# A change to a kernel

A Trainium2 kernel in Tile for eight cores. Each change is traced through the code before it is run; then its result is given, and at the end why.

## The inputs

From the reference program:

~~~python
D_MODEL = 1024
BATCH = 1
SEQ = 512
DEPTH = 1
CHUNK = 64
GDN_HEADS = 4
GDN_DK = 128
GDN_DV = 128
CONV_W = 4
GLA_HEADS = 4
GLA_DK = 64
GLA_DV = 128
GLA_RANK = 16
GLA_NORMALIZER = 16.0
HGRN_HEADS = 4
HGRN_EXPAND = 128
HGRN_DV = 128
LB_FLOOR = 1e-30
N_EXPERTS = 16
N_GROUPS = 4
EXPERTS_PER_GROUP = N_EXPERTS // N_GROUPS
TOP_K = 2
D_FF = 256
ALPHA = (2.0 * DEPTH) ** 0.25
BETA = (8.0 * DEPTH) ** -0.25
LN_EPS = 1e-5
RMS_EPS = 1e-6
GDN_QK = GDN_HEADS * GDN_DK
GDN_V = GDN_HEADS * GDN_DV
GLA_QK = GLA_HEADS * GLA_DK
GLA_V = GLA_HEADS * GLA_DV
HGRN_QK = HGRN_HEADS * HGRN_EXPAND
HGRN_V = HGRN_HEADS * HGRN_DV
SPLIT_SIZES = (GDN_QK, GDN_QK, GDN_V, GDN_HEADS, GDN_HEADS, GDN_V,
               GLA_QK, GLA_QK, GLA_V, GLA_RANK, GLA_V,
               HGRN_QK, HGRN_QK, HGRN_V, HGRN_V,
               D_MODEL, D_MODEL, D_MODEL)
SPLIT_POINTS = tuple(int(v) for v in np.cumsum(SPLIT_SIZES)[:-1])
IN_WIDTH = int(sum(SPLIT_SIZES))
~~~

The reference program's inputs, by name, type and shape, before any split over the cores:

~~~text
x: bfloat16 [1, 512, 1024]
ln0_g: bfloat16 [1024]
ln0_b: bfloat16 [1024]
w_in: bfloat16 [1, 1024, 8728]
gdn_conv: bfloat16 [1, 4, 1536]
gdn_a_log: bfloat16 [1, 4]
gdn_dt_bias: bfloat16 [1, 4]
gdn_norm: bfloat16 [1, 128]
gla_w2: bfloat16 [1, 16, 256]
gla_b2: bfloat16 [1, 256]
gla_norm: bfloat16 [1, 128]
hgrn_lb_logits: bfloat16 [1, 512]
hgrn_norm: bfloat16 [1, 128]
w_br_a: bfloat16 [1, 512, 1024]
w_br_b: bfloat16 [1, 512, 1024]
w_br_c: bfloat16 [1, 512, 1024]
w_out: bfloat16 [1, 1024, 1024]
ln1_g: bfloat16 [1, 1024]
ln1_b: bfloat16 [1, 1024]
w_router: bfloat16 [1024, 16]
router_bias: bfloat16 [16]
w_gate: bfloat16 [1, 16, 1024, 256]
w_up: bfloat16 [1, 16, 1024, 256]
w_down: bfloat16 [1, 16, 256, 1024]
ln2_g: bfloat16 [1, 1024]
ln2_b: bfloat16 [1, 1024]
~~~

## The kernel

This version passes the check below. Parts that the changes do not touch are left out, as marked.

~~~python
from contextlib import contextmanager
import numpy as np
import ml_dtypes
import concourse.bass as bass
from concourse import mybir
from concourse.libnrt import PhysicalAddress, get_dma_mask_from_physical, logical_to_physical_core_id
BF = mybir.dt.bfloat16
F32 = mybir.dt.float32
ACTF = mybir.ActivationFunctionType
OP = mybir.AluOpType
AX = mybir.AxisListType
ALL = ("core_a", "core_b", "hbm")
G8 = [list(range(8))]
ALPHA = 2.0 ** 0.25
LN_EPS = 1e-5
RMS_EPS = 1e-6
LB_FLOOR = 1e-30
DIAG_CLAMP = 38.0
A_Q, A_K, A_V, A_BETA, A_DT, A_G = 0, 512, 1024, 1536, 1540, 1544
B_Q, B_K, B_V, B_LR, B_G = 2056, 2312, 2568, 3080, 3096
C_Q, C_F, C_I, C_G, M_A = 3608, 4120, 4632, 5144, 5656
def input_shard_spec():
    return {"x": (None, ALL, None), "w_gate": (None, ALL, None, None),
            "w_up": (None, ALL, None, None), "w_down": (None, ALL, None, None)}
def _bf(a):
    return np.asarray(a, dtype=np.float32).astype(ml_dtypes.bfloat16)
# ... lines 27 to 43 left out
def kernel(tc, ins, outs):
    nc = tc.nc
    sp = nc.sync
# ... lines 47 to 49 left out
    def enter(c):
        ctx.append(c)
        return c.__enter__()
    P = enter(tc.sbuf_pool(name="sb", bufs=1))
    psum = {}
    pools = [P]
    def sb(shape, dt, name, tag=None):
        return pools[-1].tile(shape, dt, name=name, tag=tag or name)
    def pg(shape, name, dt=F32):
        return psum["g"].tile(shape, dt, name=name, tag="g")
    def pp(shape, name, dt=F32):
        return psum["p"].tile(shape, dt, name=name, tag="p")
    def pq(shape, name, dt=F32):
        return psum["q"].tile(shape, dt, name=name, tag="q")
    @contextmanager
    def scratch(name, g, p, q):
        with tc.sbuf_pool(name="sb" + name, bufs=1) as own, tc.psum_pool(name="pg" + name, bufs=g) as g_, \
                tc.psum_pool(name="pp" + name, bufs=p) as p_, tc.psum_pool(name="pq" + name, bufs=q) as q_:
            pools.append(own)
            psum.update(g=g_, p=p_, q=q_)
            yield
            pools.pop()
    V, S_, T, GP = nc.vector, nc.scalar, nc.tensor, nc.gpsimd
    NOSYNC = mybir.DependencyInfo(mybir.DependencyClass.NoSync, mybir.DependencyReason.DATA)
    SYNC = mybir.DependencyInfo(mybir.DependencyClass.Sync, mybir.DependencyReason.DATA)
    phases = [[] for _ in range(8)]
    heads = {}
    def restart():
        for n in range(8):
            phases[n] = []
        heads.clear()
    def act(out, in_, func, bias=0.0, scale=1.0, ph=1, **kw):
        r = S_.activation(out, in_, func, bias=bias, scale=scale, **kw)
        if ph in heads:
            tc.add_manual_dep(r.ins, heads[ph], NOSYNC, reason="act table order")
        elif ph:
            for n in phases[ph - 1]:
                tc.add_manual_dep(r.ins, n, NOSYNC, reason="act table order")
        phases[ph].append(r.ins.name)
        return r
    def table(name, ph):
        r = S_.preload_act_table_set(name)
        if ph:
            for n in phases[ph - 1]:
                tc.add_manual_dep(r.ins, n, NOSYNC, reason="act table order")
        phases[ph].append(r.ins.name)
        heads[ph] = r.ins.name
    NM = 8
# ... lines 98 to 102 left out
    triu_d = nc.inline_tensor(np.concatenate([np.triu(np.ones((128, 128))), comb], axis=1).astype(np.float32), name="triu")
# ... lines 104 to 108 left out
    S_.dma_start(out=xs[:], in_=ins["x"][0])
    identb_t = sb([128, 128], BF, "identb")
    identb = identb_t[:]
    S_.dma_start(out=identb, in_=id_d[:])
# ... lines 113 to 115 left out
        S_.dma_start(out=ln0g[:], in_=ins["ln0_g"].rearrange("(k p) -> p k", p=128))
        S_.dma_start(out=ln0b[:], in_=ins["ln0_b"].rearrange("(k p) -> p k", p=128))
# ... lines 118 to 120 left out
    sp.dma_start(out=W1[:], in_=w[:, :, bass.ds(off1, 128)])
    masks = sb([128, NM * 128 + 256], BF, "masks")
    triu = sb([128, 256], F32, "triu")
    def M(n):
        return masks[:, n * 128:(n + 1) * 128]
    maskS, m8T, m8, off16, off32, off64, off128, d16 = [M(n) for n in range(NM)]
    selr = masks[:, NM * 128:].rearrange("p (t o) -> p t o", t=4)
    def bc4(m, n=4):
        return m.unsqueeze(1).to_broadcast([128, n, 128])
    snd = sb([128, 6, 512], BF, "snd")
    with tc.psum_pool(name="ppL", bufs=1) as pl:
# ... lines 132 to 134 left out
        ps_wm = pl.tile([128, 512], F32, name="ps_wm", tag="w")
# ... lines 136 to 143 left out
        epsa = sb([128, 1], F32, "epsa")
# ... lines 145 to 147 left out
        def bnstats(x_t, n, name):
            st = sb([64, 2, 6], F32, name + "st")
            for u in range(2):
                V.bn_stats(st[:, u, :], x_t[:, u * 512:(u + 1) * 512])
            mv = sb([64, 2], F32, name + "mv")
            V.bn_aggr(mv[:], st[:])
            return mv
# ... lines 155 to 166 left out
        hTm = P.tile([128, 8, 64], BF, name="hTm", tag="hTm")
# ... lines 168 to 175 left out
        def after_h(r):
            tc.add_manual_dep(r.ins, hTm_w.ins.name, SYNC, reason="exchange first")
            return r
# ... lines 179 to 218 left out
    def arm_gdn():
        h = pid % 4
        restart()
        W = sb([128, 8, 898], BF, "Wg")
        L_AQ, L_AV, L_AG, L_M, L_BD = 0, 128, 256, 384, 896
# ... lines 224 to 226 left out
        def ldw(loc, off, n):
            return sp.dma_start(out=W[:, :, loc:loc + n], in_=w[:, :, off])
# ... lines 229 to 248 left out
        def proj(ps, loc, ks_, wt_=W):
            for k in ks_:
                T.matmul(ps[:], wt_[:, k, loc:loc + 128], hT[:, :, k, :], start=k == 0, stop=k == 7)
# ... lines 252 to 269 left out
        def fill(n):
            for _ in range(n):
                next(fillers, None)
        def dwk(u):
            for k in range(4):
                V.tensor_scalar(dw[:, u, k, :], identb, cwf[:, u, k:k + 1], None, OP.mult)
        def convm(u):
            ps_cv = pg([128, 4, 128], "ps_cv%d" % u)
            for c in range(4):
                for k in range(4):
                    T.matmul(ps_cv[:, c, :], xs_[u][:, c * 128 + k:c * 128 + k + 128], dw[:, u, k, :], start=k == 0, stop=k == 3)
            return ps_cv
        def silu2(u, ps_cv):
            th = sb([128, 4, 128], F32, "th%d" % u)
            act(th[:], ps_cv[:], ACTF.Tanh, scale=0.5)
            V.scalar_tensor_tensor(kq2[:, 4 * u:4 * u + 4, :] if u < 2 else v2[:], th[:], 1.0, ps_cv[:], OP.add, OP.mult)
        def bk(t_):
            return t_.unsqueeze(2).to_broadcast([128, 4, 128])
        with tc.manual_schedule(engines={mybir.EngineType.PE, mybir.EngineType.DVE, mybir.EngineType.Activation, mybir.EngineType.Pool}):
# ... lines 289 to 299 left out
            def bdm(hk):
                for k in range(4 * hk, 4 * hk + 4):
                    for r in range(8):
                        T.matmul(ps_bd[64 * (r % 2):64 * (r % 2) + 64, r // 2, :], hT[:, r, k, :], W[:, k, L_BD:L_BD + 2],
                                 start=k == 0 and r < 2, stop=k == 7, skip_group_check=True)
# ... lines 305 to 355 left out
            cv_q = convm(1)
            ps_v = pp([128, 512], "ps_v")
            proj(ps_v, L_AV, range(8))
            dd = dg
            for c in range(4):
                V.tensor_scalar(dd[:, c, :], ps_row[:, c * 128:(c + 1) * 128], cum[:, c:c + 1], 0.0, OP.subtract, OP.min)
            dec = sb([128, 4, 128], BF, "dec")
            act(dec[:], dd[:], ACTF.Exp)
# ... lines 364 to 372 left out
            def transp4(src, pt):
                for c in range(4):
                    T.transpose(pt[:, c, :], src[:, c, :], identb)
                return pt
# ... lines 377 to 381 left out
            pt_knb = transp4(knb, pg([128, 4, 128], "pt_knb", BF))
            S_.copy(knT[:], pt_kn[:])
            dec8 = sb([128, 4, 128], BF, "dec8")
            V.tensor_tensor(dec[:], dec[:], bc4(maskS), OP.mult)
# ... lines 386 to 391 left out
            def hal(name, tag=None):
                return [sb([128, 2, 128], BF, name + str(u), (tag or name) + str(u))[:] for u in range(2)]
            def mmh(name, *terms):
                ps = pg([128, 2, 128], name)
                for c in range(2):
                    for i, (l, r) in enumerate(terms):
                        lt = l if l is identb else l[:, c, :]
                        rt = r if r is identb else r[:, c, :]
                        T.matmul(ps[:, c, :], lt, rt, start=i == 0, stop=i == len(terms) - 1)
                return ps
            idb2 = identb.unsqueeze(1).to_broadcast([128, 2, 128])
            Pm, PT, PTI, P2, P2T, IP4 = [hal(n) for n in ("Pm", "PT", "PTI", "P2", "P2T", "IP4")]
            X = [hal("X%d" % l, "X%d_" % (l % 2)) for l in range(4)]
            XT = [hal("XT%d" % l, "XT%d_" % (l % 2)) for l in range(5)]
            YT = hal("YT")
            Yl = [hal("Yl%d" % l, "Yl%d_" % (l % 2)) for l in range(4)]
            NT = sb([128, 4, 128], BF, "NT")
# ... lines 409 to 413 left out
            xv = xs_[2]
            S_.copy(xv[:, 3:515], ps_v[:])
            fill(1)
            for u in range(2):
                pt_ = pg([128, 2, 128], "pt_P%d" % u, BF)
                for c in range(2):
                    T.transpose(pt_[:, c, :], PT[u][:, c, :], identb)
                S_.copy(Pm[u], pt_[:])
                GP.tensor_tensor(PTI[u], PT[u], idb2, OP.add)
            fill(1)
            noff, noff_t = [], []
            for l, m in enumerate((off16, off32, off64, off128)):
# ... lines 426 to 428 left out
                if l == 0:
                    GP.tensor_tensor(t_[:], NT[:], bc4(m), OP.mult)
            for u in range(2):
                p1 = mmh("ps_p2", (PT[u], Pm[u]))
                p2 = mmh("ps_p2t", (Pm[u], PT[u]))
                S_.copy(P2[u], p1[:])
                V.tensor_copy(P2T[u], p2[:])
            dwk(2)
# ... lines 437 to 439 left out
            for u in range(2):
                p2 = mmh("ps_p4", (P2T[u], P2[u]), (identb, identb))
                p1 = mmh("ps_yt", (P2[u], PT[u]), (identb, P2T[u]))
                S_.copy(IP4[u], p2[:])
                V.tensor_tensor(YT[u], p1[:], PTI[u], OP.add)
            cv_v = convm(2)
# ... lines 446 to 448 left out
            for u in range(2):
                p1 = mmh("ps_x", (YT[u], IP4[u]))
                p2 = mmh("ps_xt", (IP4[u], YT[u]))
                S_.copy(X[0][u], p1[:])
                V.tensor_copy(XT[0][u], p2[:])
            fill(2)
            GP.tensor_tensor(ss[:, 4:8], ss[:, 4:8], nhalf[:, 4:8], OP.pow)
            for l, m in enumerate((off32, off64, off128)):
                GP.tensor_tensor(noff_t[l + 1][:], NT[:], bc4(m), OP.mult)
            decI = sb([128, 4, 128], BF, "decI")
            atT = sb([128, 4, 128], BF, "atT")
            qnT = sb([128, 4, 128], BF, "qnT")
            qiT = sb([128, 4, 128], BF, "qiT")
            for l in range(4):
                if l == 2:
                    pt_qn = transp4(qn, pp([128, 4, 128], "pt_qn", BF))
                    ps_Q = pp([128, 4, 128], "ps_Q")
                for u in range(2):
                    py = mmh("ps_yl%d" % l, (noff[l][u], X[l][u]))
                    (S_.copy if u == 0 else V.tensor_copy)(Yl[l][u], py[:])
                if l == 0:
                    th2 = sb([128, 4, 128], F32, "th2")
                    act(th2[:], cv_v[:], ACTF.Tanh, scale=0.5)
                if l == 2:
                    S_.copy(qnT[:], pt_qn[:])
                fill(3 if l == 1 else 2)
                if l < 3:
                    for u in range(2):
                        p1 = mmh("ps_xn%d" % l, (XT[l][u], Yl[l][u]), (identb, X[l][u]))
                        S_.copy(X[l + 1][u], p1[:])
                for u in range(2):
                    p2 = mmh("ps_xtn%d" % l, (Yl[l][u], XT[l][u]))
                    V.tensor_tensor(XT[l + 1][u], p2[:], XT[l][u], OP.add)
                if l == 0:
                    V.tensor_scalar(ss[:, 4:8], ss[:, 4:8], 128.0 ** -0.5, None, OP.mult)
                    for c in range(4):
                        V.tensor_scalar(qn[:, c, :], kq2[:, 4 + c, :], ss[:, 4 + c:5 + c], None, OP.mult)
                    GP.tensor_tensor(decI[:], dec[:], bc4(identb), OP.add)
                    V.tensor_scalar(sc[:, 0, :], beta[:], 0.5, None, OP.mult)
                    V.scalar_tensor_tensor(sc[:, 2, :], sc[:, 1, :], -1.0, ecum[:], OP.mult, OP.mult)
                    V.tensor_tensor(sc[:, 3, :], ss[:, 0:4], ektl[:], OP.mult)
                    GP.tensor_tensor(kbe, kq2[:, 0:4, :], bk(sc[:, 2, :]), OP.mult)
                    GP.tensor_tensor(ks, kq2[:, 0:4, :], bk(sc[:, 3, :]), OP.mult)
                if l == 1:
                    V.scalar_tensor_tensor(v2[:], th2[:], 1.0, cv_v[:], OP.add, OP.mult)
# ... lines 494 to 507 left out
            MT = sb([128, 4, 128], BF, "MT")
            GT = sb([128, 4, 128], BF, "GT")
            Sg = sb([128, 4, 128], BF, "Sg")
            def w_(c):
                T.matmul(ps_w[:, c, :], XTf[c], kbe[:, c, :], start=True, stop=True)
            def u_(c):
                T.matmul(ps_u[:, c, :], XTf[c], vb[:, c, :], start=True, stop=True)
# ... lines 515 to 521 left out
            fill(1)
            S_.copy(wt[:, 1:4, :], ps_w[:, 1:4, :])
            V.tensor_copy(ut[:, 0:2, :], ps_u[:, 0:2, :])
            V.tensor_copy(ut[:, 2:4, :], ps_u[:, 2:4, :])
# ... lines 526 to 532 left out
            for c in (1, 2):
                V.scalar_tensor_tensor(MT[:, c, :], identf[:], elast[:, c:c + 1], ps_M[:, c - 1, :], OP.mult, OP.subtract)
            ps_G = pg([128, 4, 128], "ps_G")
            for c in (1, 2, 3):
                T.matmul(ps_G[:, c, :], wt[:, c, :], atT[:, c, :], start=True, stop=True)
            ps_oA = pp([128, 4, 128], "ps_oA")
            fill(1)
            def o_(c):
                T.matmul(ps_oA[:, c, :], ut[:, c, :], atT[:, c, :], start=True, stop=c == 0)
                if c:
                    T.matmul(ps_oA[:, c, :], Sg[:, c, :], GT[:, c, :], start=False, stop=True)
            def Sc_(c):
                ps_Sc = pg([128, 128], "ps_S%d" % c)
                T.matmul(ps_Sc[:], ks[:, c, :], ut[:, c, :], start=True, stop=False)
                T.matmul(ps_Sc[:], MT[:, c, :], Sg[:, c, :], start=False, stop=True)
                V.tensor_copy(Sg[:, c + 1, :], ps_Sc[:])
            Sc_(1)
            V.tensor_tensor(GT[:, 1:4, :], qiT[:, 1:4, :], ps_G[:, 1:4, :], OP.subtract)
            o_(0)
            fill(1)
# ... lines 553 to 556 left out
            fill(2)
            nc.scalar.copy(snd[:, 0, 0:384], ps_oA[:, 0:3, :].rearrange("p c i -> p (c i)"))
            o_(3)
            nc.scalar.copy(snd[:, 0, 384:512], ps_oA[:, 3, :])
            fill(40)
        load2()
    def arm_hg():
        h = pid % 4
        restart()
        W = sb([128, 8, 1168], BF, "Wh")
        L_CF, L_LR, L_BQ, L_BK, L_TOK, L_CQ, L_CG, L_BG, L_M = 0, 128, 144, 208, 272, 528, 656, 784, 912
# ... lines 568 to 573 left out
        def ldw(loc, off, n):
            return sp.dma_start(out=W[:, :, loc:loc + n], in_=w[:, :, off])
        with nc.allow_non_contiguous_dma("column slices"):
            ldw(L_LR, bass.ds(B_LR, 16), 16)
            sp.dma_start(out=lbl[:], in_=ins["hgrn_lb_logits"][0, bass.ds(h * 128, 128)].unsqueeze(1))
            sp.dma_start(out=w2[:], in_=ins["gla_w2"][0][:, bass.ds(h * 64, 64)])
            for u in range(2):
                sp.dma_start(out=b2[64 * u:64 * u + 64, :], in_=ins["gla_b2"][0, bass.ds(h * 64, 64)].unsqueeze(1))
            ldw(L_TOK, bass.ds(C_I + h * 128, 128), 128)
            after_h(ldw(L_CQ, bass.ds(C_Q + h * 128, 128), 128))
            after_h(ldw(L_BQ, bass.ds(B_Q + h * 64, 64), 64))
            after_h(ldw(L_BK, bass.ds(B_K + h * 64, 64), 64))
            after_h(sp.dma_start(out=masks[:], in_=mk[:]))
            after_h(ldw(L_TOK + 128, bass.ds(B_V + h * 128, 128), 128))
            after_h(ldw(L_CG, bass.ds(C_G + h * 128, 128), 128))
            after_h(ldw(L_BG, bass.ds(B_G + h * 128, 128), 128))
            after_h(ldw(L_M, bass.ds(M_A + 2048 + h * 256, 256), 256))
            after_h(sp.dma_start(out=triu[:], in_=triu_d[:]))
        GP.memset(rst[:], 1.0)
        GP.memset(rst[:].rearrange("p (c s) -> p c s", s=128)[:, :, 0:1], 0.0)
        GP.memset(zc[:], 0.0)
        GP.memset(zb[:], 0.0)
        def projT(ps, loc, m, wt_=W):
            for k in range(8):
                T.matmul(ps, wt_[:, k, loc:loc + m], hT[:, :, k, :], start=k == 0, stop=k == 7)
        lb = sb([128, 4], F32, "lb")
        V.tensor_tensor(lb[:, 0:1], lbl[:], lbl[:], OP.subtract)
        act(lb[:, 1:2], lb[:, 0:1], ACTF.Exp, ph=0)
        V.tensor_tensor(lb[:, 0:1], lb[:, 1:2], lb[:, 1:2], OP.subtract)
        V.tensor_scalar(lb[:, 0:1], lb[:, 0:1], 0.0, 1.0, OP.max, OP.min)
        lbm = sb([128, 4], F32, "lbm")
# ... lines 605 to 608 left out
        V.tensor_scalar(lbm[:, 3:4], lb[:, 0:1], -qsc, qsc, OP.mult, OP.add)
        ps_f = pp([128, 512], "ps_f")
        projT(ps_f[:], 0, 128, W1)
        Ef = sb([128, 512], F32, "early5")
# ... lines 613 to 615 left out
        sigf = sb([128, 512], F32, "early7")
        act(L1[:], Ef[:], ACTF.Ln, bias=1.0, ph=0)
        act(sigf[:], L1[:], ACTF.Exp, scale=-1.0, ph=0)
        lgf = sb([128, 512], F32, "lgf")
        act(lgf[:], sigf[:], ACTF.Ln, bias=lbm[:, 0:1], scale=lbm[:, 1:2], ph=0)
        ps_lr = pp([16, 512], "ps_lr")
        projT(ps_lr[:], L_LR, 16)
        lrT = sb([16, 512], BF, "lrT")
        S_.copy(lrT[:], ps_lr[:])
        b2f = sb([128, 1], F32, "b2f")
        V.tensor_copy(b2f[:], b2[:])
        ps_l = pp([128, 256], "ps_l")
        for u in range(2):
            T.matmul(ps_l[64 * u:64 * u + 64, :], w2[:], lrT[:, 256 * u:256 * u + 256], start=True, stop=True)
        b2f = sb([128, 1], F32, "b2f")
        V.tensor_copy(b2f[:], b2[:])
        zla = sb([128, 256], F32, "zla")
        act(zla[:], ps_l[:], ACTF.Abs, bias=b2f[:], ph=0)
        act(zla[:], zla[:], ACTF.Exp, scale=-1.0, ph=0)
        act(zla[:], zla[:], ACTF.Ln, bias=1.0, ph=0)
        zl = sb([128, 256], F32, "zl")
        V.tensor_scalar(zl[:], ps_l[:], b2f[:], 0.0, OP.add, OP.min)
        la = sb([128, 256], F32, "la")
        V.tensor_tensor(la[:], zl[:], zla[:], OP.subtract)
        vtok = sb([128, 2, 4, 128], BF, "vtok")
        for x_ in range(2):
            ps_ti = pq([128, 512], "ps_ti%d" % x_)
            projT(ps_ti[:], L_TOK + 128 * x_, 128)
            vT = sb([128, 512], BF, "vT%d" % x_)
            S_.copy(vT[:], ps_ti[:])
            ps_t = pp([128, 4, 128], "ps_t%d" % x_, BF)
            for c in range(4):
                T.transpose(ps_t[:, c, :], vT[:, c * 128:(c + 1) * 128], identb)
            V.tensor_copy(vtok[:, x_], ps_t[:])
        def diag_attn(nm, width, lg, lscale, qb, kb, vcol, stacked, z6, slot):
            n = width
            EN = V if stacked else GP
# ... lines 653 to 655 left out
            D = sb([128, n], F32, nm + "D16")
            c16 = cumt[:].rearrange("p (b s) -> p b s", s=16)
            EN.tensor_tensor(D[:].rearrange("p (b s) -> p b s", s=16), c16,
                            c16[:, :, 7:8].to_broadcast([128, n // 16, 16]), OP.subtract)
            V.tensor_scalar(D[:], D[:], DIAG_CLAMP / lscale, -DIAG_CLAMP / lscale, OP.min, OP.max)
            ep = sb([128, n], BF, nm + "ep")
# ... lines 662 to 667 left out
            for li, sz in enumerate((128, 64, 32)):
                ko, qo = z6[:, 2 * li, :], z6[:, 2 * li + 1, :]
                hf = sz // 2
                Dl = sb([128, n], F32, nm + "Dl%d" % sz)
                cb = cumt[:].rearrange("p (b s) -> p b s", s=sz)
                db = Dl[:].rearrange("p (b s) -> p b s", s=sz)
                nb = n // sz
                mid = cb[:, :, hf - 1:hf].to_broadcast([128, nb, hf])
                EN.tensor_tensor(db[:, :, 0:hf], mid, cb[:, :, 0:hf], OP.subtract)
                EN.tensor_tensor(db[:, :, hf:sz], cb[:, :, hf:sz], mid, OP.subtract)
                el = sb([128, n], BF, nm + "el%d" % sz)
                act(el[:], Dl[:], ACTF.Exp, scale=lscale)
                eb = el[:].rearrange("p (b s) -> p b s", s=sz)
                V.tensor_tensor(ko.rearrange("p (b s) -> p b s", s=sz)[:, :, 0:hf], eb[:, :, 0:hf],
                                kb[:].rearrange("p (b s) -> p b s", s=sz)[:, :, 0:hf], OP.mult)
                V.tensor_tensor(qo.rearrange("p (b s) -> p b s", s=sz)[:, :, hf:sz], eb[:, :, hf:sz],
                                qb[:].rearrange("p (b s) -> p b s", s=sz)[:, :, hf:sz], OP.mult)
                kos.append(ko)
                qos.append(qo)
# ... lines 687 to 691 left out
            Dk = sb([128, n], F32, nm + "Dk")
            EN.tensor_tensor(Dk[:].rearrange("p (c s) -> p c s", s=128), cc_[:, :, 127:128].to_broadcast([128, nch, 128]), cc_, OP.subtract)
            ek = sb([128, n], BF, nm + "ek")
            act(ek[:], Dk[:], ACTF.Exp, scale=lscale)
# ... lines 696 to 698 left out
            def sl(t_, c, a=0, b=128):
                if stacked:
                    return t_[64 * (c // 2):64 * (c // 2) + 64, (c % 2) * 128 + a:(c % 2) * 128 + b]
                return t_[:, c * 128 + a:c * 128 + b]
            At = sb([128, 4, 128], BF, nm + "At")
            groups = ((0, 1), (2, 3)) if stacked else ((0, 1, 2, 3),)
            ng = len(groups[0])
            for u, cs in enumerate(groups):
                ps_D = pp([128, ng, 128], nm + "psD%d" % u)
                ps_O = pp([128, ng, 128], nm + "psO%d" % u)
                for i, c in enumerate(cs):
                    T.matmul(ps_D[:, i, :], sl(en, c), sl(ep, c), start=True, stop=True)
                for i, c in enumerate(cs):
                    T.matmul(ps_O[:, i, :], sl(kos[0], c), sl(qos[0], c), start=True, stop=False, skip_group_check=True)
                    for b in range(2):
                        T.matmul(ps_O[64 * b:64 * b + 64, i, 64 * b:64 * b + 64], sl(kos[1], c, 64 * b, 64 * b + 64),
                                 sl(qos[1], c, 64 * b, 64 * b + 64), start=False, stop=False, skip_group_check=True)
                    for b in range(4):
                        T.matmul(ps_O[32 * b:32 * b + 32, i, 32 * b:32 * b + 32], sl(kos[2], c, 32 * b, 32 * b + 32),
                                 sl(qos[2], c, 32 * b, 32 * b + 32), start=False, stop=b == 3, skip_group_check=True)
                Au = At[:, cs[0]:cs[0] + ng, :]
                V.tensor_tensor(Au, ps_D[:], bc4(d16, ng), OP.mult)
                V.tensor_tensor(Au, ps_O[:], Au, OP.add)
            dk = 64 if stacked else 128
            pt_k = pp([128, 4, dk], nm + "ptk", BF)
            kst = sb([128, 4, dk], BF, nm + "kst")
            if stacked:
                for u in range(2):
                    T.transpose(pt_k[:, 2 * u:2 * u + 2, :].rearrange("p a b -> p (a b)"), ek[:, u * 128:(u + 1) * 128], identb)
                S_.copy(kst[:].rearrange("p (hh cc) d -> p cc hh d", hh=2), pt_k[:].rearrange("p (cc hh) d -> p cc hh d", cc=2))
            else:
                for c in range(4):
                    T.transpose(pt_k[:, c, :], ek[:, c * 128:(c + 1) * 128], identb)
                S_.copy(kst[:], pt_k[:])
            vv = vtok[:, vcol]
            ps_U = pp([128, 3, 128], nm + "psU")
            Sf = sb([128, 4, 128], F32, nm + "Sf")
            Sb = sb([128, 4, 128], BF, nm + "Sb")
            def part(c):
                return slice(64 * (c // 2), 64 * (c // 2) + 64) if stacked else slice(0, 128)
            for c in range(3):
                T.matmul(ps_U[part(c), c, :], kst[:, c, :], vv[:, c, :], start=True, stop=True)
            V.tensor_copy(Sb[part(1), 1, :], ps_U[part(0), 0, :])
            V.tensor_copy(Sf[part(0), 1, :], ps_U[part(0), 0, :])
            for c in (1, 2):
                dlc = dl[part(c), (c % 2 if stacked else c):(c % 2 if stacked else c) + 1]
                V.scalar_tensor_tensor(Sf[part(c), c + 1, :], Sf[part(c), c, :], dlc, ps_U[part(c), c, :], OP.mult, OP.add)
                V.tensor_copy(Sb[part(c + 1), c + 1, :], Sf[part(c), c + 1, :])
                if stacked and c == 1:
                    V.tensor_copy(Sf[part(2), 2, :], Sf[part(1), 2, :])
            for u, cs in enumerate(groups):
                ps_o = pp([128, ng, 128], nm + "pso%d" % u)
                for i, c in enumerate(cs):
                    T.matmul(ps_o[:, i, :], vv[:, c, :], At[:, c, :], start=True, stop=c == 0)
                    if c:
                        T.matmul(ps_o[:, i, :], Sb[part(c), c, :], sl(qi, c), start=False, stop=True)
                S_.copy(snd[:, slot, cs[0] * 128:(cs[0] + ng) * 128], ps_o[:].rearrange("p c i -> p (c i)"))
        ps_cq = pq([128, 512], "ps_cq")
        projT(ps_cq[:], L_CQ, 128)
# ... lines 758 to 761 left out
        kcb = sb([128, 512], BF, "kcb")
        GP.tensor_scalar(kcb[:], sigf[:], lbm[:, 2:3], lbm[:, 3:4], OP.mult, OP.add)
        diag_attn("c", 512, lgf, 1.0, cqb, kcb, 0, False, zc, 0)
        ps_bq = pq([128, 256], "ps_bq")
        ps_bk = pq([128, 256], "ps_bk")
        for ps, loc in ((ps_bq, L_BQ), (ps_bk, L_BK)):
            for u in range(2):
                for k in range(8):
                    T.matmul(ps[64 * u:64 * u + 64, :], W[:, k, loc:loc + 64], hT[:, 4 * u:4 * u + 4, k, :], start=k == 0, stop=k == 7)
        bqb = sb([128, 256], BF, "bqb")
        bkb = sb([128, 256], BF, "bkb")
        S_.mul(bqb[:], ps_bq[:], 0.125)
        S_.copy(bkb[:], ps_bk[:])
        diag_attn("b", 256, la, 1.0 / 16.0, bqb, bkb, 1, True, zb, 2)
        for u, loc in enumerate((L_CG, L_BG)):
            ps_gt = pq([128, 512], "ps_gt%d" % u)
            projT(ps_gt[:], loc, 128)
            tg = sb([128, 512], F32, "tg%d" % u)
            act(tg[:], ps_gt[:], ACTF.Tanh, scale=0.5)
            V.scalar_tensor_tensor(snd[:, 1 + 2 * u, :], tg[:], 1.0, ps_gt[:], OP.add, OP.mult)
        for j in range(2):
            ps_m = pq([128, 512], "ps_m%d" % j)
            projT(ps_m[:], L_M + 128 * j, 128)
            act(snd[:, 4 + j, :], ps_m[:], ACTF.Tanh, scale=0.5)
        load2()
    with tc.If(sel_arm < 4) as cmp:
        with scratch("G", 5, 1, 2):
            arm_gdn()
    with cmp.Else():
        with scratch("H", 1, 4, 3):
            arm_hg()
    tc.no_sync_barrier()
    tc_scr = scratch("T", 4, 2, 2)
    enter(tc_scr)
    rcv = sb([128, 8, 6, 64], BF, "rcv")
    with tc.collective(replica_groups=G8, shared_outs=[rcv[:]], sems=4) as cc:
        for i_, slots in enumerate(((0,), (2,), (1, 3), (4, 5))):
            inc = 0
            for j in slots:
                inc += cc.remote_dma_broadcast_einops(rcv[:, :, j, :], snd[:, j, :].rearrange("p (s t) -> p s t", s=8),
                                                      remote_sem=cc.sems[i_], rearrange="R p S t -> S p R t")
            cc.wait_inc(cc.sems[i_], inc, acquire=[rcv[:, :, j, :] for j in slots])
    restart()
    table("natural_log_exp_and_others", 2)
    GP.tensor_scalar(gnh[:], gn[:], 0.25 / ALPHA, None, OP.mult)
    l1f = sb([128, 2, 8], F32, "l1f")
    GP.tensor_copy(l1f[:], ln1c[:])
    difm = sb([128, 128], F32, "difm")
    GP.tensor_copy(difm[0:64, :], triu[0:64, 128:256])
    GP.tensor_scalar(difm[64:128, :], triu[64:128, 128:256], -1.0, None, OP.mult)
    ones_b = sb([128, 128], BF, "ones_b")
    GP.memset(ones_b[:], 1.0)
    yb = sb([128, 8, 64], BF, "yb")
    with tc.manual_schedule(engines={mybir.EngineType.PE, mybir.EngineType.DVE, mybir.EngineType.Activation}):
        sq = sb([128, 12, 64], BF, "sq3")
        rr = sb([128, 12, 64], BF, "rr3")
        z = sb([128, 12, 64], BF, "z3")
        lr_ = sb([128, 12, 64], F32, "lnr")
        ps_wa = pq([128, 512], "ps_wa")
        for _ in range(9):
            T.matmul(ps_wa[:], identb, hTm[:].rearrange("p k t -> p (k t)"), start=True, stop=True)
        grp = [(slice(0, 4), slice(0, 4), 0), (slice(4, 8), slice(4, 8), 0), (slice(8, 12), slice(4, 8), 2)]
        ps_s = []
        for x_, (o, r, sl) in enumerate(grp):
            sq_w = V.tensor_tensor(sq[:, o, :], rcv[:, r, sl, :], rcv[:, r, sl, :], OP.mult)
            if x_ < 2:
                r_ = sp.dma_start(out=wd[:, 2 * x_:2 * x_ + 2, :], in_=ins["w_down"][0, x_].rearrange("(f p) n -> p f n", p=128))
                tc.add_manual_dep(r_.ins, sq_w.ins.name, SYNC, reason="exchange first")
            ps_s.append((pp if x_ < 2 else pq)([128, 4, 64], "ps_s%d" % x_))
            T.matmul(ps_s[x_][:], ones_b[:], sq[:, o, :], start=True, stop=True)
        def ln_(x_):
            act(lr_[:, grp[x_][0], :], ps_s[x_][:], ACTF.Ln, bias=epsr[:], scale=1.0 / 128.0, ph=2)
        def ex_(x_):
            act(rr[:, grp[x_][0], :], lr_[:, grp[x_][0], :], ACTF.Exp, scale=-0.5, ph=2)
        ln_(0)
        ex_(0)
        ln_(1)
        ln_(2)
        ex_(1)
        ex_(2)
        for x_, (o, r, sl) in enumerate(grp):
            V.scalar_tensor_tensor(z[:, o, :], rcv[:, r, sl, :], gnh[:, x_:x_ + 1], rcv[:, r, sl + 1, :], OP.mult, OP.mult)
        for x_, (o, r, sl) in enumerate(grp):
            V.tensor_tensor(z[:, o, :], z[:, o, :], rr[:, o, :], OP.mult)
        acc = None
        for x_ in range(3):
            yx = sb([128, 8, 64], F32, "yx%d" % x_) if x_ < 2 else yb
            tmp = yx if x_ == 0 else sb([128, 8, 64], F32, "ytmp%d" % x_)
            for u in range(2):
                ps_b = pg([128, 4, 64], "ps_b%d%d" % (x_, u))
                for dc in range(4):
                    for f in range(4):
                        T.matmul(ps_b[:, dc, :], wbr[:, x_, f, (4 * u + dc) * 128:(4 * u + dc + 1) * 128], z[:, 4 * x_ + f, :], start=f == 0, stop=f == 3)
                q = slice(4 * u, 4 * u + 4)
                if x_ == 1:
                    V.scalar_tensor_tensor(tmp[:, q, :].rearrange("p (r j) t -> p r j t", j=2), rcv[:, 4 + 2 * u:6 + 2 * u, 4:6, :], 1.0,
                                           ps_b[:].rearrange("p (r j) t -> p r j t", j=2), OP.add, OP.mult)
                else:
                    V.scalar_tensor_tensor(tmp[:, q, :], rcv[:, x_ + u, 2:6, :], 1.0, ps_b[:], OP.add, OP.mult)
                if x_:
                    (GP if x_ == 1 else V).tensor_tensor(yx[:, q, :], tmp[:, q, :], acc[:, q, :], OP.add)
            acc = yx
        ps_x1 = pp([128, 512], "ps_x1")
        for u in range(2):
            for kk in range(4):
                T.matmul(ps_x1[64 * u:64 * u + 64, kk * 128:(kk + 1) * 128], hTm[:, 4 * u + kk, :], identb, start=kk == 0, stop=False, skip_group_check=True)
        for k in range(8):
            for u in range(2):
                T.matmul(ps_x1[64 * u:64 * u + 64, :], yb[:, k, :], wo[:, k, u * 512:(u + 1) * 512], start=False, stop=k == 7, skip_group_check=True)
        def warm(n):
            ps_w1 = pq([128, 512], "ps_w1")
            for _ in range(n):
                T.matmul(ps_w1[:], identb, hTm[:].rearrange("p k t -> p (k t)"), start=True, stop=True)
        def ln_stats(ps_x, name, ph, warm_=None):
            st = sb([128, 6], F32, name + "st")
            V.bn_stats(st[:], ps_x[:])
            mv = sb([128, 2], F32, name + "mv")
            V.bn_aggr(mv[:], st[:])
            ps_m = pp([128, 3], name + "psm")
            T.matmul(ps_m[:, 0:2], triu[:, 128:256], mv[:], start=True, stop=True)
            T.matmul(ps_m[:, 2:3], difm[:], mv[:, 0:1], start=True, stop=True, skip_group_check=True)
            if warm_ is not None:
                warm_()
            mo = sb([128, 3], F32, name + "mo")
            dm = sb([128, 1], F32, name + "dm")
            V.tensor_copy(dm[:], ps_m[:, 2:3])
            V.scalar_tensor_tensor(mo[:, 2:3], dm[:], dm[:], ps_m[:, 1:2], OP.mult, OP.add)
            V.tensor_copy(mo[:, 0:1], ps_m[:, 0:1])
            act(mo[:, 2:3], mo[:, 2:3], ACTF.Ln, bias=epsa[:], ph=ph)
            act(mo[:, 2:3], mo[:, 2:3], ACTF.Exp, scale=-0.5, ph=ph)
            return mo
        warm(5)
        mo1 = ln_stats(ps_x1, "ln1", 2, lambda: warm(7))
        table("exp_and_others", 3)
        xn1 = sb([128, 512], BF, "xn1")
        V.tensor_scalar(xn1[:], ps_x1[:], mo1[:, 0:1], mo1[:, 2:3], OP.subtract, OP.mult)
        pt1 = pp([128, 4, 128], "pt1", BF)
        for kk in range(4):
            T.transpose(pt1[:, kk, :], xn1[:, kk * 128:(kk + 1) * 128], identb)
        warm(3)
        h1m = sb([128, 2, 8, 32], BF, "h1m")
        pt1v = pt1[:].rearrange("p kk (u hf t) -> p hf u kk t", u=2, hf=2)
        h1T = wbr[:, 0].rearrange("p f n -> p (f n)").rearrange("p (hf r k t) -> p hf r k t", hf=2, r=8, k=8)
        cAll = sb([16, 8, 64], BF, "cAll")
        for hf in range(2):
            for k in range(8):
                g_, b_ = l1f[:, 0, k:k + 1], l1f[:, 1, k:k + 1]
                if k % 4 == 3:
                    S_.activation(h1m[:, hf, k, :], pt1v[:, hf, k // 4, k % 4, :], ACTF.Identity, bias=b_, scale=g_)
                else:
                    V.tensor_scalar(h1m[:, hf, k, :], pt1v[:, hf, k // 4, k % 4, :], g_, b_, OP.mult, OP.add)
        cb = sb([128, 2, 8, 64], BF, "cb")
        hm = sb([128, 4, 4, 8, 16], BF, "hm")
        rY = [wbr[:, 1, t, :] for t in range(4)]
        sY = [wbr[:, 2, t, :] for t in range(4)]
        def gu_mm(hf, j, mid=None):
            e, f = j // 2, j % 2
            p1 = pg([128, 8, 32], "ps_1%d%d" % (hf, j))
            p2 = pg([128, 8, 32], "ps_2%d%d" % (hf, j))
            for k in range(8):
                T.matmul(p1[:], wg[:, e, k, f * 128:(f + 1) * 128], h1T[:, hf, :, k, :], start=k == 0, stop=k == 7)
            if mid is not None:
                mid()
            for k in range(8):
                T.matmul(p2[:], wu[:, e, k, f * 128:(f + 1) * 128], h1T[:, hf, :, k, :], start=k == 0, stop=k == 7)
            return p1, p2
        def gu_act(hf, j, p1, p2):
            e = j // 2
            tt = sb([128, 8, 32], F32, "mt%d" % (j % 2))
            act(tt[:], p1[:], ACTF.Tanh, scale=0.5, ph=3)
            sg = sb([128, 8, 32], BF, "ms%d" % (j % 2))
            V.scalar_tensor_tensor(sg[:], tt[:], 1.0, p1[:], OP.add, OP.mult)
            hr = sb([128, 8, 32], BF, "mh%d" % (j % 2))
            V.tensor_tensor(hr[:], sg[:], p2[:], OP.mult)
            def scale():
                V.tensor_tensor(hm[:, j, 2 * hf:2 * hf + 2].rearrange("p t r q -> p r t q"), hr[:].rearrange("p r (t q) -> p r t q", t=2),
                                cb[:, e, :, 32 * hf:32 * hf + 32].rearrange("p r (t q) -> p r t q", t=2), OP.mult)
            return scale
        def combine_cast():
            for e in range(2):
                ps_cb = pq([128, 512], "ps_cb%d" % e)
                T.matmul(ps_cb[:], selE[:, e, :], cAll[:].rearrange("p r t -> p (r t)"), start=True, stop=True)
                S_.copy(cb[:, e].rearrange("p r t -> p (r t)"), ps_cb[:])
        def down(t, us=(0, 1)):
            for u in us:
                ps_y = pp([128, 512], "ps_y%d%d" % (t, u))
                for j in range(4):
                    T.matmul(ps_y[:], hm[:, j, t].rearrange("p r q -> p (r q)"), wd[:, j, u * 512:(u + 1) * 512], start=j == 0, stop=j == 3)
                if t == 3 and u == 1:
                    V.tensor_copy(sY[t][:, 512:768], ps_y[:, 0:256])
                    S_.copy(sY[t][:, 768:1024], ps_y[:, 256:512])
                else:
                    (S_.copy if u == 0 else V.tensor_copy)(sY[t][:, u * 512:(u + 1) * 512], ps_y[:])
        def sum_res():
            for u in range(2):
                for kk in range(4):
                    for hf in range(2):
                        T.matmul(ps_x2[64 * u + 32 * hf:64 * u + 32 * hf + 32, kk * 128:(kk + 1) * 128], h1m[:, hf, 4 * u + kk, :], identb,
                                 start=kk == 0, stop=False, skip_group_check=True)
        def sum_in(t):
            for u in range(2):
                T.matmul(ps_x2[64 * u:64 * u + 64, :], selr[:, t, :], rY[t][:, u * 512:(u + 1) * 512], start=False, stop=t == 3, skip_group_check=True)
        with tc.collective(replica_groups=G8, shared_outs=[h1T, cAll[:]], sems=3) as cc:
            for hf in range(2):
                inc = cc.remote_dma_broadcast_einops(h1T[:, hf].rearrange("p r k t -> p r (k t)"), h1m[:, hf].rearrange("p k t -> p (k t)"),
                                                     remote_sem=cc.sems[hf], repeat="R p f -> S p R f")
                cc.wait_inc(cc.sems[hf], inc, acquire=[h1T[:, hf]])
            ps_r = pp([64, 16], "ps_r")
            for hf in range(2):
                for k in range(8):
                    T.matmul(ps_r[32 * hf:32 * hf + 32, :], h1m[:, hf, k, :], wr[:, k, :], start=k == 0, stop=k == 7, skip_group_check=True)
            scs = sb([64, 16], F32, "scs")
            act(scs[:], ps_r[:], ACTF.Tanh, scale=0.5, ph=3)
            V.tensor_scalar(scs[:], scs[:], 0.5, 0.5, OP.mult, OP.add)
            sel = sb([64, 4, 4], F32, "sel")
            V.tensor_tensor(sel[:].rearrange("p a b -> p (a b)"), scs[:], rb[:], OP.add)
            mx = sb([64, 4, 2], F32, "mx")
            mn = sb([64, 4, 2], F32, "mn")
            V.tensor_tensor(mx[:], sel[:, :, 0:2], sel[:, :, 2:4], OP.max)
            V.tensor_tensor(mn[:], sel[:, :, 0:2], sel[:, :, 2:4], OP.min)
            t4 = sb([64, 5, 4], F32, "t4")
            V.tensor_tensor(t4[:, 0, :], mx[:, :, 0], mx[:, :, 1], OP.max)
            V.tensor_tensor(t4[:, 1, :], mx[:, :, 0], mx[:, :, 1], OP.min)
            V.tensor_tensor(t4[:, 2, :], mn[:, :, 0], mn[:, :, 1], OP.max)
            V.tensor_tensor(t4[:, 1, :], t4[:, 1, :], t4[:, 2, :], OP.max)
            V.tensor_tensor(t4[:, 3, :], t4[:, 0, :], t4[:, 1, :], OP.add)
            gm = sb([64, 1], F32, "gm")
            V.reduce_max(gm[:], t4[:, 3, :], axis=AX.X)
            V.tensor_scalar(t4[:, 4, :], t4[:, 3, :], gm[:], None, OP.is_ge)
            emask = sb([64, 4, 4], F32, "emask")
            V.tensor_tensor(emask[:], sel[:], t4[:, 1, :].unsqueeze(2).to_broadcast([64, 4, 4]), OP.is_ge)
            V.tensor_tensor(emask[:], emask[:], t4[:, 4, :].unsqueeze(2).to_broadcast([64, 4, 4]), OP.mult)
            cmb = sb([64, 16], F32, "cmb")
            V.tensor_tensor(cmb[:], emask[:].rearrange("p a b -> p (a b)"), scs[:], OP.mult)
# ... lines 996 to 1000 left out
            warm(5)
            pt_c = pp([16, 64], "pt_c", BF)
            pend = [gu_mm(0, 0)]
            pend.append(gu_mm(0, 1, lambda: T.transpose(pt_c[:], cmbb[:], identb[0:64, 0:64])))
# ... lines 1005 to 1019 left out
        with tc.collective(replica_groups=G8, shared_outs=[wbr[:, 1]], sems=5) as cc:
            def piece(t):
                down(t)
                inc = cc.remote_dma_broadcast_einops(rY[t], sY[t], remote_sem=cc.sems[t], rearrange="R (S p) c -> S (R p) c")
                cc.wait_inc(cc.sems[t], inc, acquire=[rY[t]])
            pend = [gu_mm(1, 0)]
            piece(0)
            gu_act(1, 0, *pend[0])()
            piece(1)
            for j in range(1, 4):
                pend.append(gu_mm(1, j))
                gu_act(1, j, *pend[j])()
                if j > 1:
                    sum_in(j - 2)
            table("natural_log_exp_and_others", 4)
            piece(2)
            for u in range(2):
                c_ = slice(u * 512, (u + 1) * 512)
                down(3, (u,))
                inc = cc.remote_dma_broadcast_einops(rY[3][:, c_], sY[3][:, c_], remote_sem=cc.sems[3 + u], rearrange="R (S p) c -> S (R p) c")
                cc.wait_inc(cc.sems[3 + u], inc, acquire=[rY[3][:, c_]])
            sum_in(2)
            sum_in(3)
        mo2 = ln_stats(ps_x2, "ln2", 4)
        xg = sb([128, 512], F32, "xg")
        fin = sb([128, 2, 256], BF, "fin")
        fv = wo[:, 0:4, :].rearrange("p a b -> p (a b)").rearrange("p (q r n) -> p q r n", q=2, r=8)
        with tc.collective(replica_groups=G8, shared_outs=[fv], sems=2) as cc:
            for q in range(2):
                V.scalar_tensor_tensor(xg[:, 256 * q:256 * q + 256], ps_x2[:, 256 * q:256 * q + 256], mo2[:, 0:1], ln2r[:, 0, 256 * q:256 * q + 256], OP.subtract, OP.mult)
                V.scalar_tensor_tensor(fin[:, q, :], xg[:, 256 * q:256 * q + 256], mo2[:, 2:3], ln2r[:, 1, 256 * q:256 * q + 256], OP.mult, OP.add)
            for arm in tc.SwitchCoreId([mybir.EngineType.Pool]):
                rank, first = arm.logical % 8, arm.logical - arm.logical % 8
                phys = [logical_to_physical_core_id(first + r, arm.node_id_4, trn_type="TRN2") for r in range(8)]
                assert phys[rank] == arm.pa.phys
                masks_ = [get_dma_mask_from_physical(p, phys[0]) for p in phys]
                to = PhysicalAddress.from_phys(phys[0])
                assert to.rid == arm.pa.rid
                for q in range(2 if rank else 0):
                    cc.remote_dma(fv[:, q, rank, :], fin[:, q, :], remote_sem=cc.sems[q], pid=to.pnc, routing_id=to.rid, dma_engine_mask=masks_[rank])
                if rank == 0:
                    cc.wait_entry_barrier(synchronizes=[])
                    for q in range(2):
                        cc.wait_inc(cc.sems[q], sum(m.bit_count() for m in masks_[1:]), acquire=[fv[:, q]])
        for u in range(2):
            (sp if u == 0 else S_).dma_start(out=outs[0][0][0:64, 512 * u:512 * u + 512], in_=fin[64 * u:64 * u + 64].rearrange("p q n -> p (q n)"))
        for q in range(2):
            for u in range(2):
                (sp if u == 0 else S_).dma_start(out=outs[0][0].rearrange("(r t) (u q n) -> u q t r n", r=8, u=2, q=2)[u, q, :, 1:8], in_=fv[64 * u:64 * u + 64, q, 1:8])
    for c in reversed(ctx):
        c.__exit__(None, None, None)
~~~

## The check

Each version is built for the chip and then run in the instruction-level simulator with its race detector on. The run must end, and the outputs must be finite and agree with the reference within bounds. A version can fail by a data race, a semaphore race, a deadlock, NaN or inf, wrong values, a read of memory that it has not written, or a refusal by the build. The simulator fills memory that was never written with NaN and refuses most reads of bytes that still belong to an earlier tile. Tile gives a tile its slot at its first write; tiles of one tag take their slots in the order in which the code first writes them, while other ready work may be reordered; a deadlock over slots is found when the kernel is built. The race detector takes semaphore waits and drains, with what follows from them, as order. Queue order serves between TensorE's matmuls and transposes, except in the row-tile case below; on another engine it does not order a compute instruction's write after an earlier compute instruction's read, whatever the distance. It also counts as data races, when nothing orders them, two engines on one PSUM bank and 32-partition quadrant, reads included; two matmuls from different row tiles of one tiling mode into one bank and quadrant; and two Pool instructions in which different Q7 cores both read or both write the same 16 partitions, the cores being counted from each operand's start partition. A wait on an engine's compute instruction covers its earlier compute instructions. Most reads of SBUF or PSUM bytes last written under another tensor's name are refused, padding included.

## Change 1, to the kernel above

~~~diff
--- before.py
+++ after.py
@@ -804,13 +804,10 @@
     restart()
     table("natural_log_exp_and_others", 2)
     GP.tensor_scalar(gnh[:], gn[:], 0.25 / ALPHA, None, OP.mult)
+    ones_b = sb([128, 128], BF, "ones_b")
+    GP.memset(ones_b[:], 1.0)
     l1f = sb([128, 2, 8], F32, "l1f")
     GP.tensor_copy(l1f[:], ln1c[:])
-    difm = sb([128, 128], F32, "difm")
-    GP.tensor_copy(difm[0:64, :], triu[0:64, 128:256])
-    GP.tensor_scalar(difm[64:128, :], triu[64:128, 128:256], -1.0, None, OP.mult)
-    ones_b = sb([128, 128], BF, "ones_b")
-    GP.memset(ones_b[:], 1.0)
     yb = sb([128, 8, 64], BF, "yb")
     with tc.manual_schedule(engines={mybir.EngineType.PE, mybir.EngineType.DVE, mybir.EngineType.Activation}):
         sq = sb([128, 12, 64], BF, "sq3")
@@ -877,17 +874,15 @@
             V.bn_stats(st[:], ps_x[:])
             mv = sb([128, 2], F32, name + "mv")
             V.bn_aggr(mv[:], st[:])
-            ps_m = pp([128, 3], name + "psm")
-            T.matmul(ps_m[:, 0:2], triu[:, 128:256], mv[:], start=True, stop=True)
-            T.matmul(ps_m[:, 2:3], difm[:], mv[:, 0:1], start=True, stop=True, skip_group_check=True)
+            V.scalar_tensor_tensor(mv[:, 1:2], mv[:, 0:1], mv[:, 0:1], mv[:, 1:2], OP.mult, OP.add)
+            ps_m = pp([128, 2], name + "psm")
+            T.matmul(ps_m[:], triu[:, 128:256], mv[:], start=True, stop=True)
             if warm_ is not None:
                 warm_()
             mo = sb([128, 3], F32, name + "mo")
-            dm = sb([128, 1], F32, name + "dm")
-            V.tensor_copy(dm[:], ps_m[:, 2:3])
-            V.scalar_tensor_tensor(mo[:, 2:3], dm[:], dm[:], ps_m[:, 1:2], OP.mult, OP.add)
+            V.scalar_tensor_tensor(mo[:, 2:3], ps_m[:, 0:1], ps_m[:, 0:1], ps_m[:, 1:2], OP.mult, OP.subtract)
             V.tensor_copy(mo[:, 0:1], ps_m[:, 0:1])
-            act(mo[:, 2:3], mo[:, 2:3], ACTF.Ln, bias=epsa[:], ph=ph)
+            act(mo[:, 2:3], mo[:, 2:3], ACTF.Ln, bias=epsa[:], scale=-1.0, ph=ph)
             act(mo[:, 2:3], mo[:, 2:3], ACTF.Exp, scale=-0.5, ph=ph)
             return mo
         warm(5)
@@ -904,12 +899,9 @@
         h1T = wbr[:, 0].rearrange("p f n -> p (f n)").rearrange("p (hf r k t) -> p hf r k t", hf=2, r=8, k=8)
         cAll = sb([16, 8, 64], BF, "cAll")
         for hf in range(2):
-            for k in range(8):
-                g_, b_ = l1f[:, 0, k:k + 1], l1f[:, 1, k:k + 1]
-                if k % 4 == 3:
-                    S_.activation(h1m[:, hf, k, :], pt1v[:, hf, k // 4, k % 4, :], ACTF.Identity, bias=b_, scale=g_)
-                else:
-                    V.tensor_scalar(h1m[:, hf, k, :], pt1v[:, hf, k // 4, k % 4, :], g_, b_, OP.mult, OP.add)
+            a_ = sb([128, 2, 4, 32], F32, "aff1%d" % hf)
+            V.tensor_tensor(a_[:], pt1v[:, hf], l1f[:, 0, :].rearrange("p (u kk) -> p u kk", u=2).unsqueeze(3).to_broadcast([128, 2, 4, 32]), OP.mult)
+            V.tensor_tensor(h1m[:, hf], a_[:].rearrange("p u kk t -> p (u kk) t"), l1f[:, 1, :].unsqueeze(2).to_broadcast([128, 8, 32]), OP.add)
         cb = sb([128, 2, 8, 64], BF, "cb")
         hm = sb([128, 4, 4, 8, 16], BF, "hm")
         rY = [wbr[:, 1, t, :] for t in range(4)]
@@ -947,11 +939,7 @@
                 ps_y = pp([128, 512], "ps_y%d%d" % (t, u))
                 for j in range(4):
                     T.matmul(ps_y[:], hm[:, j, t].rearrange("p r q -> p (r q)"), wd[:, j, u * 512:(u + 1) * 512], start=j == 0, stop=j == 3)
-                if t == 3 and u == 1:
-                    V.tensor_copy(sY[t][:, 512:768], ps_y[:, 0:256])
-                    S_.copy(sY[t][:, 768:1024], ps_y[:, 256:512])
-                else:
-                    (S_.copy if u == 0 else V.tensor_copy)(sY[t][:, u * 512:(u + 1) * 512], ps_y[:])
+                (S_.copy if (u == 0) != (t == 3) else V.tensor_copy)(sY[t][:, u * 512:(u + 1) * 512], ps_y[:])
         def sum_res():
             for u in range(2):
                 for kk in range(4):
@@ -1061,8 +1049,7 @@
                     cc.wait_entry_barrier(synchronizes=[])
                     for q in range(2):
                         cc.wait_inc(cc.sems[q], sum(m.bit_count() for m in masks_[1:]), acquire=[fv[:, q]])
-        for u in range(2):
-            (sp if u == 0 else S_).dma_start(out=outs[0][0][0:64, 512 * u:512 * u + 512], in_=fin[64 * u:64 * u + 64].rearrange("p q n -> p (q n)"))
+        sp.dma_start(out=outs[0][0][0:64, :].rearrange("t (u c) -> u t c", u=2), in_=fin[:].rearrange("p q n -> p (q n)"))
         for q in range(2):
             for u in range(2):
                 (sp if u == 0 else S_).dma_start(out=outs[0][0].rearrange("(r t) (u q n) -> u q t r n", r=8, u=2, q=2)[u, q, :, 1:8], in_=fv[64 * u:64 * u + 64, q, 1:8])
~~~

### Trace

1. Hunks in diff order.
 - (a) `difm` and its two GP instructions go; `ones_b` and its memset move ahead of `l1f`.
 - (b) `ln_stats`: a new in-place DVE write of `mv[:, 1:2]`; `ps_m` shrinks from [128, 3] to [128, 2] with one matmul; `dm` and its copy go; `mo[:, 2:3]` now comes from one DVE instruction on `ps_m`; the `Ln` gets `scale=-1.0`.
 - (c) The affine after the first norm: sixteen small DVE/ACT instructions become four DVE ones through new tiles `aff10` and `aff11`.
 - (d) `down`: the three-way evacuation for t = 3 becomes one copy per u.
 - (e) The store of `fin` becomes one DMA on SP.

2. Hunk (a): who still needs `difm`? Its only printed reader is `T.matmul(ps_m[:, 2:3], difm[:], ...)`, which goes in hunk (b). `ones_b` is written in full by `GP.memset(ones_b[:], 1.0)` before `T.matmul(ps_s[x_][:], ones_b[:], ...)` in code order, and Tile tracks that write-to-read pair. The two removed GP reads of `triu` carried a wait on the `triu` load. The remaining printed reader is `triu[:, 128:256]` as the matmul's stationary operand, which is a tracked read of its own. The neighbouring Pool instructions (`gnh`, memset, `l1f`) write three different tiles, and every operand starts at partition 0, so each Q7 core stays on its own 16 partitions. Nothing breaks here.

3. Hunk (b), algebra. The fill of `comb` is left out. The old form adds the squared `difm` term to the combined variance. `difm` negates the lower 64 rows of `comb`, which fits a matrix that averages the two halves p and p + 64 of a token row. With halves (m1, v1) and (m2, v2), the old result is (v1+v2)/2 + ((m1-m2)/2)^2. The new `mv[:, 1:2]` becomes v + m*m per half, so column 1 of `ps_m` is (v1+m1^2+v2+m2^2)/2, and subtracting ((m1+m2)/2)^2 gives the same variance. The new instruction computes mean*mean minus column 1, which is minus the variance. `act(..., ACTF.Ln, bias=epsa[:], scale=-1.0)` then evaluates ln(var + eps). The sign is consistent, and so is the `Exp` with scale -0.5.

4. Hunk (b), the in-place write: `V.scalar_tensor_tensor(mv[:, 1:2], mv[:, 0:1], mv[:, 0:1], mv[:, 1:2], OP.mult, OP.add)`. All operands are in SBUF and start at partition 0. The output equals in1 exactly, one element per partition, so there is no partial overlap. It follows `V.bn_aggr(mv[:], st[:])` on the same engine. The Trainium skill warns that a Vector read after a Vector write needs a semaphore, and Tile generates one from the tracked tile access. The matmul then reads both columns of `mv` after this write.

5. Hunk (b), the matmul. `T.matmul(ps_m[:], triu[:, 128:256], mv[:], start=True, stop=True)` writes 2 columns on 128 partitions of one bank. The second `start=True` matmul into the same bank is gone, so no second clearing happens. Both columns are written before either is read.

6. Hunk (b), operands of the new reader: `V.scalar_tensor_tensor(mo[:, 2:3], ps_m[:, 0:1], ps_m[:, 0:1], ps_m[:, 1:2], OP.mult, OP.subtract)`. Is each operand legal on VectorE? in0 is `ps_m[:, 0:1]`, a tensor input in PSUM. The scalar is `ps_m[:, 0:1]`, a pointer scalar in PSUM. in1 is `ps_m[:, 1:2]`, a second tensor input in PSUM. The Trainium skill's PSUM page says a VectorE instruction may take at most one tensor input from PSUM, that pointer scalars do not count, and that with two the chip reads the second as zeros without an error. Without the pointer scalar, two PSUM tensor inputs remain.

7. Does the passing code ever do this? The removed lines `V.tensor_copy(dm[:], ps_m[:, 2:3])` and `V.scalar_tensor_tensor(mo[:, 2:3], dm[:], dm[:], ps_m[:, 1:2], ...)` keep exactly one tensor input in PSUM. So do `V.scalar_tensor_tensor(sg[:], tt[:], 1.0, p1[:], ...)`, where `tt` is SBUF, and the pair on `Au`, which takes `ps_D` and `ps_O` in two instructions. The `dm` copy was what kept the instruction legal, and it is removed. The operand rule is broken in both calls, `ln1` and `ln2`, on every schedule.

8. If such an instruction were let through as the chip treats it, column 1 would be zero and `mo[:, 2:3]` would be mean^2. The `Ln` would take eps - mean^2, with eps of the order of `LN_EPS` 1e-5. Any token whose mean exceeds about 0.003 in magnitude gives a negative argument and hence NaN. A machine that models neither the rule nor the zeros would give the right value, by step 3.

9. Hunk (c). `pt1v[:, hf]` has the shape [128, 2, 4, 32] from "p hf u kk t". The gamma view is [128, 2, 4] expanded to [128, 2, 4, 32]. One input is PSUM (`pt1`, BF), the other SBUF. For k = 4u + kk the old index was `pt1v[:, hf, k // 4, k % 4, :]`, so k = 0 is (0,0), k = 5 is (1,1) and k = 7 is (1,3); the flattening "(u kk)" matches. `a_` is fully written before it is read, and `h1m[:, hf]` is [128, 8, 32]. The two tiles cost 1024 bytes each per partition, while `difm` returned 512. ACT no longer reads the bank of `pt1`, which only removes a cross-engine pair.

10. Hunk (d). `(u == 0) != (t == 3)`: t = 0, u = 0 gives `S_.copy`; t = 0, u = 1 gives DVE. For t = 3, u = 0 gives True != True, so DVE; u = 1 gives False != True, so `S_.copy`. Each copies all 512 columns, so `sY[3]` is complete for each u before its broadcast on `cc.sems[3 + u]`. The semaphore counts are untouched, and one engine reads each `ps_y`.

11. Hunk (e). The destination `"t (u c) -> u t c"` has the shape [2, 64, 512]; the source `fin[:]` as "p (q n)" is [128, 512]. Element order agrees, since partition p = 64u + t and c = 256q + n. The ranks differ, whereas the replaced pair had [64, 512] on both sides. The Trainium skill does not say whether the builder accepts differing ranks with equal counts, so this stays a secondary risk. Destination rows 0 to 63 are disjoint from r = 1..7 of the other stores.

12. Weighing. The PSUM operand fault of step 6 is certain on every schedule and concerns a plain operand rule, so it is expected first as a refusal when the instruction is built. The second possibility is NaN through step 8. Step 11 would also be a refusal. A pass remains only if the two-PSUM-input rule is not enforced or modelled. The forecast is that the build refuses this version.

Verdict before the run: the build refuses it (chance of passing: 17 in 100).

### Result

The version was refused by the build.

~~~text
ValueError: I-1610: both tensor inputs of this Vector instruction are in PSUM, and the engine takes the second as zeros. Copy one of them to SBUF first
I-1610 was traced at kernel.py:983
~~~

## Trying a fix

Step 6 found this fault: in0 `ps_m[:, 0:1]` and in1 `ps_m[:, 1:2]` are the two PSUM inputs of I-1610. By the hunk headers that instruction is line 883, so 983 likely counts 100 unprinted lines. The mean can be brought to SBUF first; the existing copy into `mo[:, 0:1]` supplies it.

~~~diff
--- before.py
+++ after.py
@@ -881,6 +881,6 @@
                 warm_()
             mo = sb([128, 3], F32, name + "mo")
-            V.scalar_tensor_tensor(mo[:, 2:3], ps_m[:, 0:1], ps_m[:, 0:1], ps_m[:, 1:2], OP.mult, OP.subtract)
             V.tensor_copy(mo[:, 0:1], ps_m[:, 0:1])
+            V.scalar_tensor_tensor(mo[:, 2:3], mo[:, 0:1], mo[:, 0:1], ps_m[:, 1:2], OP.mult, OP.subtract)
             act(mo[:, 2:3], mo[:, 2:3], ACTF.Ln, bias=epsa[:], scale=-1.0, ph=ph)
             act(mo[:, 2:3], mo[:, 2:3], ACTF.Exp, scale=-0.5, ph=ph)
~~~

The only PSUM tensor input left is `ps_m[:, 1:2]`, in both the `ln1` and `ln2` calls. The copy now precedes its reader, and Tile tracks that pair on `mo`; column 2 is written apart from column 0. No tile or bank is added and the values stay those of step 3. The main remaining risk is the merged `fin` store, whose sides differ in rank, [2, 64, 512] against [128, 512], and which the first refusal may have hidden. Chance of passing: 77 in 100.

The patched version passed the check.

The pass confirms that the two PSUM inputs were the refused pair. The try's remark on 100 unprinted lines is a guess, which the pass does not test. The patch cures the fault: one tensor input stays in PSUM, and every part of the change is kept. It gives up only the independence of the variance instruction from the copy into `mo[:, 0:1]`. The other hunks passed together, none tested alone, and the patched version was not run on a chip.

## Why change 1 failed

The deciding rule stands in the Trainium skill's PSUM page: a VectorE instruction may take at most one tensor input from PSUM, and a pointer scalar does not count. Before the change, `V.tensor_copy(dm[:], ps_m[:, 2:3])` put the first input and the scalar in SBUF. The patched version gets the same protection from the copy into `mo[:, 0:1]`, placed ahead of its reader.

On a chip. The build refuses this version, so no program exists and nothing reaches a chip.

The trace in hindsight. The forecast was right. Steps 6 and 7 decided it, and both hold: one separates the tensor inputs from the pointer scalar, the other names the copy that had kept the instruction legal. Step 8 takes `epsa` to be of the order of `LN_EPS`, whose fill is not printed, and its outcome was not run. Step 3 likewise infers the content of `comb`; the pass of the patched version supports its sign and variance algebra in the simulator. The doubt in step 11 about differing ranks is settled for the build and the simulator, since the patched version keeps the single `fin` store. The reordered `ones_b`, the four-instruction affine and the new `down` copies are also in the patched version.

To carry over. When a change drops an SBUF copy of a PSUM value and feeds PSUM slices straight to `scalar_tensor_tensor`, count the tensor inputs in PSUM apart from the pointer scalar. More than one is refused; an SBUF copy of one of them, placed ahead of the instruction, leaves one.
